# A change to a kernel

A Trainium2 kernel in raw Bass. Each change is traced through the code before it is run; then its result is given, and at the end why.

## The inputs

From the reference program:

~~~python
D_MODEL = 1024
BATCH = 1
SEQ = 256
DEPTH = 2
DEC_BATCH = 8
DEC_SEQ = 1
PAST_LEN = 2048
PAGE_SIZE = 128
N_EVEN = (DEPTH + 1) // 2
N_ODD = DEPTH // 2
MIX_A = D_MODEL // 2
MIX_B = D_MODEL - MIX_A
HG_HEAD_DIM = 128
HG_HEADS = MIX_A // HG_HEAD_DIM
GDN_HEAD_DIM = 128
GDN_HEADS = MIX_B // GDN_HEAD_DIM
GDN_CONV = 4
POOL_WINDOWS = (2, 4, 8, 16)
POOL_GROUPS = len(POOL_WINDOWS)
POOL_GROUP_DIM = D_MODEL // POOL_GROUPS
POOL_BUF = max(POOL_WINDOWS) - 1
D_FF = ((8 * D_MODEL // 3 + 127) // 128) * 128
IN_EVEN = 4 * MIX_A + 4 * MIX_B + 2 * GDN_HEADS
HG_CHUNK = 32
GDN_CHUNK = 64
EPS = 1e-6
kernel_name = 'hybrid_hgrn2_gdn_pool_decoder_step'
~~~

The reference program's inputs, by name, type and shape:

~~~text
x_prompt: float32 [1, 256, 1024]
x_sample: float32 [8, 1, 1024]
state_hgrn: float32 [1, 8, 4, 128, 128]
state_gdn: float32 [1, 8, 4, 128, 128]
state_gdn_conv: float32 [1, 8, 3, 1536]
state_pool: float32 [1, 8, 15, 1024]
hgrn_lb: float32 [1, 512]
w_in_even: float32 [1, 1024, 4104]
hgrn_norm_w: float32 [1, 128]
gdn_conv_w: float32 [1, 4, 1536]
gdn_a_log: float32 [1, 4]
gdn_dt_bias: float32 [1, 4]
gdn_norm_w: float32 [1, 128]
w_out_even: float32 [1, 1024, 1024]
pool_w_in: float32 [1, 1024, 1024]
pool_w_group: float32 [1, 4, 256, 256]
pool_scale: float32 [1, 1024]
norm_ffn1: float32 [2, 1024]
ffn1_w_gate: float32 [2, 1024, 2816]
ffn1_w_up: float32 [2, 1024, 2816]
ffn1_w_down: float32 [2, 2816, 1024]
norm_mix: float32 [2, 1024]
norm_ffn2: float32 [2, 1024]
ffn2_w_gate: float32 [2, 1024, 2816]
ffn2_w_up: float32 [2, 1024, 2816]
ffn2_w_down: float32 [2, 2816, 1024]
final_norm: float32 [1024]
~~~

## The kernel

This version passes the check below. Parts that the changes do not touch are left out, as marked.

~~~python
from contextlib import ExitStack
import numpy as np
import concourse.bass as bass
from concourse import mybir
F32 = mybir.dt.float32
F32R = mybir.dt.float32r
BF16 = mybir.dt.bfloat16
U16 = mybir.dt.uint16
ALU = mybir.AluOpType
ACT = mybir.ActivationFunctionType
P = 128
EPS = 1e-6
# ... lines 13 to 19 left out
HEADS, DH = 4, 128
# ... lines 21 to 32 left out
READ = {1: 4, 2: 5, 4: 6, 5: 7}
# ... lines 34 to 47 left out
def build(nc, A, O_):
# ... lines 49 to 55 left out
    with ctx:
# ... lines 57 to 138 left out
        KV3 = sb("KV3", [P, 2, 3, 32])
        KM = sb("KM", [96, HEADS, P], F32R)
        VM = sb("VM", [96, NSAMP, P], F32R)
        fold = sb("fold", [P, 32])
        headm = sb("headm", [96, HEADS])
# ... lines 144 to 152 left out
        ps = ctx.enter_context(nc.psum_tensor("ps", [P, 8, 512], F32))
# ... lines 154 to 168 left out
        def st(name):
            if name not in stage_sem:
                stage_sem[name] = sem(name)
            return stage_sem[name]
        PROW = VN[:, 0:2, :].rearrange("p i n -> p (i n)")[:, 0:KD * 23]
        block = ctx.enter_context(nc.Block())
        rstd2 = rstd[:, :].unsqueeze(1).broadcast_to([P, 2, TOK])
# ... lines 176 to 208 left out
        def both(a, step, l, mixed=False):
# ... lines 210 to 272 left out
        def even_scalar(act, tick, link, norm, root):
# ... lines 274 to 277 left out
            def tap0(c0):
                act.wait_ge(p_ready, c0 // 2 + 2 if c0 == 8 else (2 if c0 == 4 else 4))
                for c in range(c0, c0 + 4):
                    w = C_CONV + (CONV - 1) * CT + c
                    ins = A.activation(conv_acc(c), PT[:, 16 + c, 0:PROMPT], ACT.Identity, scale=par[:, w:w + 1])
# ... lines 283 to 285 left out
            slots(2, 6)
            tap0(4)
            slots(6, 7)
            act.wait_ge(st("gate_rows"), 1)
            A.activation(GB[:, 6, :], GB[:, 7, :], ACT.Sigmoid).then_inc(st("gate_act"), 1)
            link(A.activation(GB[:, 1, :], GB[:, 0, :], ACT.Abs))
            link(A.activation(GB[:, 3, :], GB[:, 1, :], ACT.Exp, scale=-1.0))
            slots(7, 8)
            A.activation(ab8[:, 2:3], ab8[:, 1:2], ACT.Exp)
            A.activation(GB[:, 4, :], GB[:, 3, :], ACT.Ln, bias=1.0).then_inc(st("gate_act"), 1)
            slots(8, 10)
            tap0(0)
            slots(10, 14)
            tap0(8)
            act.wait_ge(st("conv"), 1)
            for g in range(2):
                for c in range(CH):
                    A.activation(C[:, 4 * g:4 * g + 4, c * P:(c + 1) * P], conv_sums(g, c), ACT.Silu)
            A.activation(C[:, 0:8, PROMPT:TOK], C[:, 0:8, PROMPT:TOK], ACT.Silu).then_inc(st("conv_silu"), 1)
            slots(14, 15)
            act.wait_ge(st("tok_T"), 1)
            A.copy(SMALL[:, 0:32], ps[:, 6, 0:32]).then_inc(st("gb_tok"), 1)
            act.wait_ge(st("conv_silu"), 1)
            A.activation(hn[:, :, :], C[:, 0:8, :], ACT.Square).then_inc(st("norm_sq"), 1)
            slots(15, 16)
            act.wait_ge(st("gb_rows_mm"), 1)
            A.activation(SMALL[:, 96:128], ps[:, 7, 0:32], ACT.Exp)
            A.copy(SMALL[:, 128:160], ps[:, 7, 32:64]).then_inc(st("bs"), 1)
            act.wait_ge(st("cum_mm"), 2)
            A.activation(QE[:, :, :], psA[:, 4:8, :], ACT.Exp)
            A.activation(SMALL[:, 64:68], psA[:, 0:4, P - 1], ACT.Exp)
            A.activation(SMALL[:, 68:72], psA[:, 4:8, 0], ACT.Exp).then_inc(st("ebl"), 1)
            slots(16, 18)
            act.wait_ge(st("ncum"), 1)
            A.activation(SMALL[:, 48:56], SMALL[:, 40:48], ACT.Exp, scale=-1.0).then_inc(st("ebt"), 1)
            act.wait_ge(st("dec_diff"), 1)
            A.activation(DEC[:, :, :], DEC[:, :, :], ACT.Exp).then_inc(st("dec_exp"), 1)
            act.wait_ge(st("norm_ss"), 1)
            A.activation(RN[:, 0:HALF], ps[:, 7, 0:HALF], ACT.Sqrt, bias=eps[:, 0:1]).then_inc(st("norm_root"), 1)
            slots(18, 22)
            act.wait_ge(st("conv"), 2)
            for c in range(CH):
                A.activation(C[:, 8:12, c * P:(c + 1) * P], conv_sums(2, c), ACT.Silu)
            A.activation(C[:, 8:12, PROMPT:TOK], C[:, 8:12, PROMPT:TOK], ACT.Silu).then_inc(st("conv_silu"), 1)
            def decay_state(j):
                act.wait_ge(st(f"samp_in{j if j < 6 else j - 6}"), 16 if j < 6 else 32)
                h = j % 4
                for b in range(NSAMP):
                    col = SMALL[:, 96 + 8 * h + b:97 + 8 * h + b] if j < 4 else GG[:, h, PROMPT + b:PROMPT + b + 1]
                    ins = A.activation(SV(j)[:, b, :], SV(j)[:, b, :], ACT.Identity, scale=col)
                ins.then_inc(st("samp_dec"), 1)
            act.wait_ge(st("bs"), 1)
            for j in range(4):
                decay_state(j)
                slots(22 + j, 23 + j)
            act.wait_ge(p_ready, 10)
            act.wait_ge(st("conv"), 2)
            act.wait_ge(st("crow"), 1)
            qa, fa = PT[:, 0:4, :], PT[:, 4:8, :]
            qpv = QP.rearrange("p (h t) -> p h t", h=4)
            ksv = KS.rearrange("p (h t) -> p h t", h=4)
            A.activation(GG[:, :, :], fa, ACT.Sigmoid).then_inc(st("hg_g"), 1)
            A.activation(ksv, fa[:, :, 0:PROMPT], ACT.Sigmoid, scale=-1.0)
            A.activation(SMALL[:, 192:224].rearrange("p (h b) -> p h b", h=4), fa[:, :, PROMPT:TOK],
                         ACT.Sigmoid, scale=-1.0)
            slots(26, 27)
            act.wait_ge(st("tiles_T"), 1)
            A.copy(VT[:, :, :], psB).then_inc(st("tiles_copied"), 1)
            slots(27, 28)
            A.activation(qpv, qa[:, :, 0:PROMPT], ACT.Silu)
            A.activation(SMALL[:, 224:256].rearrange("p (h b) -> p h b", h=4), qa[:, :, PROMPT:TOK],
                         ACT.Silu).then_inc(st("hg_in"), 1)
            slots(28, 30)
            act.wait_ge(st("samp_read"), 1)
            A.copy(READS, ps[:, 6, :]).then_inc(st("read_rows"), 1)
            slots(30, 31)
            act.wait_ge(st("tiles_T"), 3)
            act.wait_ge(st("hg_in"), 1)
            A.copy(HVT, psD).then_inc(st("tiles_copied"), 1)
            act.wait_ge(st("samp_vn"), 1)
# ... lines 366 to 371 stand in the diff
                act.wait_ge(st("samp_read"), y + 2)
                A.copy(HREADS[y], ps[:, 7, 0:128]).then_inc(st("read_rows"), 1)
            for l in range(1, LEVELS):
                act.wait_ge(st("inv_x"), l)
                if l == 1:
                    act.wait_ge(st("inv"), 1)
                A.copy(X, psX).then_inc(st("inv_xc"), 1)
                if l > 1:
                    act.wait_ge(st("inv_u"), l - 1)
                    for side, bank in ((0, psV), (1, psT)):
                        if l < LEVELS - 1:
                            ins = A.copy(tiles(UP, l, side), tiles(bank, l, side))
                        else:
                            ins = A.copy(U[:, 4 * side:4 * side + 4, :], bank)
                    ins.then_inc(st("inv"), 1)
                if l == 3:
                    act.wait_ge(p_ready, 16)
                    gates[0]()
                if l == 1:
                    act.wait_ge(st("kv3"), 1)
                    A.copy(KVH[:, 0, :], SMALL[:, 192:224])
                    A.copy(KVH[:, 1, :].rearrange("p (h b) -> p h b", h=4), PT[:, 8:12, PROMPT:TOK])\
                        .then_inc(st("kv_hi"), 1)
                if l == LEVELS - 1:
                    gates[1]()
                    read_rows(1)
                    act.wait_ge(st("gates"), 1)
                    A.activation(PT[:, 12:16, :], PT[:, 12:16, :], ACT.Identity, scale=par[:, C_HGN:C_HGN + 1])
                    A.activation(PT[:, 28:32, :], PT[:, 28:32, :], ACT.Identity, scale=par[:, C_GDN:C_GDN + 1])\
                        .then_inc(st("gates"), 1)
                if l in READ:
                    decay_state(READ[l])
                if l == 4:
                    read_rows(0)
            act.wait_ge(st("s1_mm"), 1)
            A.copy(S1[:, :, :], psA[:, 0:4, :]).then_inc(st("s1"), 1)
            act.wait_ge(st("tiles_T"), 5)
            A.copy(HKT, psC).then_inc(st("tiles_copied"), 1)
            act.wait_ge(st("hs_mm"), 1)
            A.copy(HS1, ps[:, 2, :]).then_inc(st("hs1"), 1)
            A.activation(RN2[0:1, 0:1], eps[0:1, 0:1], ACT.Sqrt)
            act.wait_ge(st("ho_mm"), 1)
            act.wait_ge(st("norm_ss"), 1)
            A.activation(hn[:, 0:4, 0:PROMPT], psC.rearrange("p (h c) t -> p h (c t)", h=4), ACT.Square)
            act.wait_ge(st("so"), 2)
            A.activation(hn[:, 0:4, PROMPT:TOK], O[:, 0:4, PROMPT:TOK], ACT.Square).then_inc(st("norm_sq"), 1)
            act.wait_ge(st("norm_ss"), 2)
            act.wait_ge(st("qk_n"), 2)
            A.activation(RN[:, 0:HALF], ps[:, 2, 0:HALF], ACT.Sqrt, bias=eps[:, 0:1], scale=1.0 / DH).then_inc(st("norm_root"), 1)
            samples_stored(act, (4, 5))
            def round_o(tiles):
                for k in tiles:
                    act.wait_ge(st("o_norm"), k + 1)
                    A.copy(x_hi[:, k, :], O[:, k, :]).then_inc(st("o_hi"), 1)
            round_o(range(2))
            act.wait_ge(st("o_mm"), 1)
            for c in range(CH):
                A.activation(hn[:, 4:8, c * P:(c + 1) * P], psA[:, 4 * c:4 * c + 4, :], ACT.Square)
            A.activation(hn[:, 4:8, PROMPT:TOK], O[:, 4:8, PROMPT:TOK], ACT.Square).then_inc(st("norm_sq"), 1)
            round_o(range(2, 4))
            act.wait_ge(st("norm_ss"), 3)
            A.activation(RN2[:, 0:HALF], ps[:, 6, 0:HALF], ACT.Sqrt, bias=eps[:, 0:1], scale=1.0 / DH).then_inc(st("norm_root"), 1)
            tick(S_WOUT)
            round_o(range(4, KD))
            for q in range(8):
                if q:
                    tick(S_WOUT + q)
                if q in (3, 4):
                    norm(2, range(2 * q - 6, 2 * q - 4))
            norm(2, range(4, 8))
        def odd_scalar(act, tick, norm, root):
            tick(S_PIN)
            root(4)
            for q in range(1, 4):
                tick(S_PIN + q)
            for q in range(4, 8):
                tick(S_PIN + q)
            norm(5, range(4))
            tick(S_FFN[3])
            norm(5, range(4, KD))
        @block.scalar
        def _(act):
# ... lines 454 to 470 left out
            def scaled(n, d):
                out = parts(n)[0][:, d, :] if n < 6 else XH[:, d * TOK:(d + 1) * TOK]
                nc.scalar.activation(out, x[:, d, :], ACT.Identity,
                                     scale=par[:, 8 * n + d:8 * n + d + 1]).then_inc(xwhi_done, 1)
# ... lines 475 to 540 left out
            nc.scalar.activation(seed[:, :], eps[:, 0:1], ACT.Identity)
# ... lines 542 to 585 left out
            for c in range(CH):
                act.wait_ge(st("y_T"), 2 * c + 1)
                nc.scalar.activation(PTf[:, c * D:c * D + 512], ps[:, 2 + 2 * c, :], ACT.Identity,
                                     scale=rinv[:, c:c + 1]).then_inc(st("y_ok0"), 1)
# ... lines 590 to 593 left out
        def even_vector(dve, tick, link, residual, weighted, root_inverse):
# ... lines 595 to 622 left out
            V.tensor_tensor(WAB[:, :, 0:8], WAB[:, :, 0:8], par[:, 8:16].unsqueeze(2).broadcast_to([P, KD, 8]), ALU.mult)\
# ... lines 624 to 658 left out
            def wall(j):
                return par[:, C_CONV + j * CT:C_CONV + (j + 1) * CT].unsqueeze(2).broadcast_to([P, CT, NSAMP])
# ... lines 661 to 673 left out
            for y in range(2):
                ins = V.tensor_tensor(SMALL[0:8, 256 + 32 * y:288 + 32 * y].rearrange("p (h b) -> p h b", h=4),
                                      GB[:, 5 + y, PROMPT:TOK].unsqueeze(1).broadcast_to([8, 4, NSAMP]),
                                      ident[0:8, 4 * y:4 * y + 4].unsqueeze(2).broadcast_to([8, 4, NSAMP]), ALU.mult)
# ... lines 678 to 684 left out
            slots(15, 16)
            evacuate(7)
            link(tap(8, 1))
            tap(8, 0).then_inc(st("conv"), 1)
            dve.wait_ge(st("gb_tok"), 1)
            tokv = SMALL[:, 0:32].rearrange("p (c y j) -> p c y j", c=2, y=2)
            beta = SMALL[:, 56:64]
            V.tensor_copy(beta.rearrange("p (c h) -> p c h", c=2), tokv[:, :, 1, 4:8])
            link(V.tensor_scalar(SMALL[:, 72:80].rearrange("p (c h) -> p c h", c=2), tokv[:, :, 1, 4:8], -1.0,
                                 None, ALU.mult))
            dve.wait_ge(st("cum_mm"), 1)
            V.tensor_scalar(SMALL[:, 40:48], ps[:, 6, 32:40], -1.0, None, ALU.mult).then_inc(st("ncum"), 1)
            dve.wait_ge(st("ncum"), 1)
            dve.wait_ge(st("ebl"), 1)
            dve.wait_ge(st("conv_silu"), 1)
            for i in range(8):
                ins = V.tensor_scalar(DEC[:, i, :], psA[:, i, :], SMALL[:, 40 + i:41 + i], 0.0, ALU.add, ALU.min)
            ins.then_inc(st("dec_diff"), 1)
            slots(16, 18)
            dve.wait_ge(st("norm_root"), 1)
            link(V.reciprocal(RN[:, 0:HALF], RN[:, 0:HALF]))
            V.tensor_scalar(RN[:, 0:HALF], RN[:, 0:HALF], qscale[:, 0:1], None, ALU.mult).then_inc(st("norm_r"), 1)
            slots(18, 19)
            for y, t0 in ((0, 4), (1, 0)):
                dve.wait_ge(st("norm_bc"), y + 1)
                V.tensor_tensor(C[:, t0:t0 + 4, :], C[:, t0:t0 + 4, :], ps[:, 4:8, 0:TOK], ALU.mult)\
                    .then_inc(st("qk_n"), 1)
                slots(19 + y, 20 + y)
            dve.wait_ge(st("dec_exp"), 1)
            V.tensor_copy(SMALL[:, 80:84], DEC[:, 0:4, P - 1])
            link(V.tensor_copy(SMALL[:, 84:88], DEC[:, 4:8, 0]))
            def by_chunk(a):
                return a[:, :, :].rearrange("p (c h) n -> p c h n", c=CH)
            def masks(a):
                return a[:, :, :].unsqueeze(2).broadcast_to([P, CH, 4, P])
            link(V.tensor_tensor(by_chunk(AT), by_chunk(DEC), masks(strict),
                                 ALU.mult))
            link(V.tensor_tensor(by_chunk(DEC), by_chunk(DEC), masks(causal),
                                 ALU.mult))
            slots(21, 24)
            dve.wait_ge(st("gram_mm"), 1)
            for i in range(8):
                ins = V.scalar_tensor_tensor(AT[:, i, :], psA[:, i, :], SMALL[:, 72 + i:73 + i], AT[:, i, :],
                                             ALU.mult, ALU.mult)
            link(ins)
            V.tensor_tensor(AT[:, 0:4, :], AT[:, 0:4, :], AT[:, 4:8, :], ALU.add).then_inc(st("gdn_in"), 1)
            slots(24, 25)
            dve.wait_ge(st("gram_mm"), 2)
            V.tensor_tensor(DEC[:, :, :], DEC[:, :, :], psB, ALU.mult).then_inc(st("gdn_in"), 1)
            slots(25, 26)
            dve.wait_ge(st("ebl"), 1)
            dve.wait_ge(st("qk_n"), 2)
            V.tensor_tensor(QE[:, :, :], QE[:, :, :], C[:, 0:4, P:2 * P], ALU.mult).then_inc(st("gdn_in"), 1)
            smp = slice(PROMPT, TOK)
            def hb(ap):
                return ap.rearrange("p (h b) -> p h b", h=4)
            vn, kq, tmp2 = WV[:, 0, :], WV[:, 1, :], WV[:, 2, :]
            V.tensor_tensor(hb(kq), C[:, 4:8, smp], C[:, 0:4, smp], ALU.mult).then_inc(st("samp_kq"), 1)
            dve.wait_ge(st("qk_zero"), 1)
            for bh in range(2):
                for y in range(2):
                    ins = V.tensor_copy(QK4[:, :, bh, :, 2 * bh + y],
                                        C[:, 4 * y:4 * y + 4, PROMPT + 4 * bh:PROMPT + 4 * bh + 4])
            ins.then_inc(st("qk4"), 1)
            rd = ps[:, 6, :].rearrange("p (h bl m) -> p h bl m", h=4, bl=4)[:, :, :, 0:4]\
                .rearrange("p h bl (bh y) -> p h bh bl y", bh=2)
            rdq = SMALL[:, 352:384]
            def hbb(ap):
                return ap.rearrange("p h (bh bl) -> p h bh bl", bh=2)
            def kv_parts(y, keys, values):
                dve.wait_ge(st("kv_hi"), y + 1)
                if y:
                    dve.wait_ge(st("kv_T"), 1)
                hi = KVH[:, :, :].bitcast(F32)
                k3, v3 = KV3[:, 0], KV3[:, 1]
                V.tensor_copy(k3[:, 0:2, :], hi[:, 0, :].unsqueeze(1).broadcast_to([P, 2, 32]))
                V.tensor_copy(v3[:, 0:3:2, :], hi[:, 1, :].unsqueeze(1).broadcast_to([P, 2, 32]))
                V.tensor_tensor(hb(k3[:, 2, :]), keys, hb(hi[:, 0, :]), ALU.subtract)
                V.tensor_tensor(hb(v3[:, 1, :]), values, hb(hi[:, 1, :]), ALU.subtract).then_inc(st("kv3"), 1)
            def kv_rows(y):
# ... lines 765 to 772 stand in the diff
            idb = ident[:, :].unsqueeze(1).broadcast_to([P, 8, P])
            def mask(m, n=4):
                return lvl[:, m, :].bitcast(U16).unsqueeze(1).broadcast_to([P, n, P])
            def halves(m, l, side, n=4):
                return half_cols(lvl[:, m, :].bitcast(U16), l, side).unsqueeze(1).broadcast_to([P, n, P >> (l + 1), 1 << l])
            def parts_of(bank, l):
                v = bank.rearrange("p h (c j r) -> p h c j r", c=CH, r=1 << l)
                return v[:, :, 0], v[:, :, 1]
            def merge(a, l, bank):
                c0, c1 = parts_of(bank, l)
                V.copy_predicated(tiles(a[:, 4:8, :], l, 0), halves(LEVELS + l, l, 0), c0)
                return V.copy_predicated(tiles(a[:, 0:4, :], l, 1), halves(l, l, 1), c1)
            def merge_att(l):
                return V.copy_predicated(tiles(ATT, l, 1),
                                         halves(l, l, 1, 8),
                                         tiles(psC, l, 1))
            dve.wait_ge(st("conv_rows_out"), 16)
            V.tensor_copy(T[:, :, :], idb)
            slots(26, 27)
            link(V.tensor_copy(UP, idb[:, 0:4, :]))
            slots(27, 28)
            dve.wait_ge(st("gdn_in"), 1)
            for side, m in ((0, LEVELS), (1, 0)):
                ins = V.copy_predicated(tiles(UP, 1, side), halves(m, 1, side), tiles(AT[:, 0:4, :], 1, side))
            ins.then_inc(st("inv"), 1)
            slots(28, 29)
            dve.wait_ge(st("tiles_T"), 2)
            V.copy_predicated(T[:, 4:8, :], mask(LEVELS), psX)
            V.copy_predicated(T[:, 0:4, :], mask(0), psX).then_inc(st("inv_tc"), 1)
            slots(29, 30)
            dve.wait_ge(st("hg_in"), 1)
            link(V.tensor_scalar(SMALL[:, 224:256], SMALL[:, 224:256], DH ** -0.5, None, ALU.mult))
            V.tensor_tensor(WV[:, 3, :], SMALL[:, 192:224], SMALL[:, 224:256], ALU.mult).then_inc(st("samp_kq"), 1)
            link(V.scalar_tensor_tensor(QG.rearrange("p (h t) -> p h t", h=4), QP.rearrange("p (h t) -> p h t", h=4),
                                        DH ** -0.5, GG[:, :, 0:PROMPT], ALU.mult, ALU.mult))
            V.tensor_scalar(QP, QP, DH ** -0.5, None, ALU.mult).then_inc(st("hg_q"), 1)
            dve.wait_ge(st("qk_zero"), 2)
            hq = SMALL[:, 224:256].rearrange("p (y z bh bl) -> p y z bh bl", y=2, z=2, bh=2)
            for z in range(2):
                for bh in range(2):
                    ins = V.tensor_copy(HQ4[:, :, z, bh, :, 2 * z + bh], hq[:, :, z, bh, :])
            ins.then_inc(st("qk4"), 1)
            rdh = SMALL[:, 256:288].rearrange("p (y z bh bl) -> p y z bh bl", y=2, z=2, bh=2)
            def read_columns(y):
                dve.wait_ge(st("read_T"), y + 2)
                V.tensor_copy(rdh[:, y].rearrange("p z bh bl -> p (z bh) bl"),
                              ps[:, 7, 256 + 128 * y:384 + 128 * y].rearrange("p (bl m) -> p m bl", bl=4)[:, 0:4, :])\
                    .then_inc(st("qk4"), 1)
            evacuate(14)
            V.memset(ATT[:, :, :], 0.0).then_inc(st("hg_merge"), 1)
            dve.wait_ge(st("read_T"), 1)
            V.tensor_copy(hbb(hb(rdq)), rd[:, :, :, :, 0])
            link(V.tensor_tensor(hbb(hb(tmp2)), hbb(C[:, 8:12, smp]), rd[:, :, :, :, 1], ALU.subtract))
            V.tensor_tensor(vn, tmp2, SMALL[:, 128:160], ALU.mult).then_inc(st("samp_vn"), 1)
            kv_parts(0, C[:, 4:8, smp], hb(vn))
            g = GG[:, :, 0:PROMPT]
            def level_update(l):
                half = 1 << l
                n = 1024 // (2 * half)
                if l == 0:
                    gv = g.rearrange("p h (j two) -> p h j two", two=2)
                    lb, rb = gv[:, :, :, 0], gv[:, :, :, 1]
                    q4 = QG.rearrange("p (h j two) -> p h j two", h=4, two=2)[:, :, :, 1]
                    k4 = KS.rearrange("p (h j two) -> p h j two", h=4, two=2)[:, :, :, 0]
                else:
                    tv = total(l - 1).rearrange("p (j two) -> p j two", two=2)
                    q4 = QG.rearrange("p (j two r) -> p j two r", two=2, r=half)[:, :, 1, :]
                    k4 = KS.rearrange("p (j two r) -> p j two r", two=2, r=half)[:, :, 0, :]
                    lb = tv[:, :, 0].unsqueeze(2).broadcast_to([P, n, half])
                    rb = tv[:, :, 1].unsqueeze(2).broadcast_to([P, n, half])
                V.tensor_tensor(k4, k4, rb, ALU.mult).then_inc(st("hg_k"), 1)
                V.tensor_tensor(q4, q4, lb, ALU.mult).then_inc(st("hg_lvl"), 1)
            def new_state(j):
                dve.wait_ge(st("samp_dec"), j + 1)
                dve.wait_ge(st("samp_outer"), j + 1)
                V.tensor_tensor(SV(j), SV(j), psD, ALU.add).then_inc(st("samp_new"), 1)
            kv_rows(0)
            evacuate(15)
            for r in range(LEVELS + 1):
                if 1 <= r < LEVELS:
# ... lines 853 to 860 left out
                if r == LEVELS:
                    dve.wait_ge(st("tiles_T"), 4)
                    read_columns(1)
                    V.tensor_tensor(KT[:, :, :], psA, SMALL[:, 80:88].unsqueeze(2).broadcast_to([P, 8, P]), ALU.mult)\
                        .then_inc(st("kt"), 1)
                    dve.wait_ge(st("vn_mm"), 1)
                    V.tensor_tensor(VN[:, 0:4, :], psB[:, 0:4, :], beta[:, 0:4].unsqueeze(2).broadcast_to([P, 4, P]),
# ... lines 868 to 895 left out
            totc = total(LEVELS - 1).rearrange("p (h c) -> p h c", h=4)[:, :, 1:2].broadcast_to([P, 4, P])
# ... lines 897 to 899 left out
            link(V.tensor_tensor(VN[:, 4:8, :], psA[:, 4:8, :],
                                 SMALL[:, 52:56].unsqueeze(2).broadcast_to([P, 4, P]), ALU.mult))
            V.tensor_tensor(VT[:, 4:8, :], VT[:, 4:8, :], VN[:, 4:8, :], ALU.subtract).then_inc(st("rhs1"), 1)
            dve.wait_ge(st("s1"), 1)
            V.tensor_tensor(S2[:, :, :], S1[:, :, :], SMALL[:, 68:72].unsqueeze(2).broadcast_to([P, 4, P]), ALU.mult)
# ... lines 905 to 909 left out
            V.tensor_tensor(VN[:, 4:8, :], psB[:, 0:4, :], beta[:, 4:8].unsqueeze(2).broadcast_to([P, 4, P]), ALU.mult)\
# ... lines 911 to 970 left out
        def odd_vector(dve, tick, link, residual, root_inverse):
# ... lines 972 to 982 left out
            V.tensor_tensor(SMALL[:, 64:128].rearrange("p (g n) -> p g n", g=4), ps[:, 1, 0:64].rearrange("p (g n) -> p g n", g=4),
                            cnt[:, :, 15:16].broadcast_to([P, 4, 16]), ALU.mult).then_inc(st("hist_sums"), 1)
            end = PAD + PROMPT
            for m, gi in enumerate(GROUPS):
# ... lines 987 to 1007 left out
                V.tensor_tensor(out[:, :, 0:16], win[:, :, 0:16],
                                cnt[:, gi, :].unsqueeze(1).broadcast_to([P, 2, 16]), ALU.mult)
# ... lines 1010 to 1020 left out
        def _(dve):
# ... lines 1022 to 1033 left out
            def residual(scale, ended, n=None, tiles=range(KD)):
                for z in tiles:
                    d = tile_of(n, z)
                    dve.wait_ge(*ended(d))
                    sc = scale if isinstance(scale, float) else scale[:, d:d + 1]
# ... lines 1039 to 1114 left out
            def constants():
# ... lines 1116 to 1120 left out
                nc.vector.tensor_tensor(headm[:, :], f3[:, :, 0], f3[:, :, 1], ALU.add)
                link(nc.vector.tensor_tensor(diagm[:, :], f3[:, 0, :], f3[:, 1, :], ALU.add))
                for b in range(2, NSAMP):
                    if b < 4:
                        nc.vector.tensor_tensor(diagm[:, :], diagm[:, :], f3[:, b, :], ALU.add)
                    ins = nc.vector.tensor_tensor(headm[:, :], headm[:, :], f3[:, :, b], ALU.add)
# ... lines 1127 to 1182 left out
            nc.vector.tensor_tensor(PTf[:, 2 * D:2 * D + KD * NSAMP].rearrange("p (k b) -> p k b", k=KD),
                                    XH[:, :].rearrange("p (k t) -> p k t", k=KD)[:, :, PROMPT:TOK],
                                    rsam[:, :].unsqueeze(1).broadcast_to([P, KD, NSAMP]), ALU.mult).then_inc(st("y_ok1"), 1)
        def even_tensor(pe, mm, three, blk_slot, first_slots, xw_slot):
            tr = nc.tensor.transpose
# ... lines 1188 to 1201 left out
            for k in range(KD):
                j = 32 * (k % 4)
                ins = mm(ps[j:j + 32, 7, 0:TOK], WAB[:, k, :], x[:, k, :], start=k < 4, stop=k > 3)
            ins.then_inc(st("gb_mm"), 1)
            slots(4, 6)
            def rows_of(g):
                return part_sel[:, 24 - 8 * g:56 - 8 * g]
            pe.wait_ge(st("consts"), 2)
            pe.wait_ge(st("gb_parts"), 1)
            mm(ps[0:8, 7, 0:TOK], fold[:, 0:8], RN2[:, :], start=True, stop=True).then_inc(st("gb_mm"), 1)
            slots(6, 14)
            slots(14, 16)
            pe.wait_ge(st("gate_act"), 1)
            pe.wait_ge(st("gate_rows"), 2)
            for c in range(2):
                for y, row in ((0, 5), (1, 6)):
                    ins = tr(ps[:, 6, 16 * c + 8 * y:16 * c + 8 * y + 8], GB[:, row, c * P:(c + 1) * P], ident[0:8, 0:8])
            ins.then_inc(st("tok_T"), 1)
            pe.wait_ge(st("gate_rows"), 3)
            mm(ps[:, 7, 0:64], ones[0:8, :], SMALL[0:8, 256:320], start=True, stop=True).then_inc(st("gb_rows_mm"), 1)
            slots(16, 17)
            pe.wait_ge(st("gb_tok"), 1)
            gt = SMALL[:, 0:32].rearrange("p (c y j) -> p c y j", c=2, y=2)
            for c in range(CH):
                ins = mm(ps[:, 6, 32 + 4 * c:36 + 4 * c], causal[:, c, :], gt[:, c, 0, 0:4], start=True, stop=True)
            ins.then_inc(st("cum_mm"), 1)
            for i, (c, h) in enumerate(ch):
                ins = mm(psA[:, i, :], gt[:, c, 0, h:h + 1].broadcast_to([P, P]), causal[:, c, :], start=True, stop=True)
            ins.then_inc(st("cum_mm"), 1)
            pe.wait_ge(st("norm_sq"), 1)
            pe.wait_ge(st("consts"), 4)
            pe.wait_ge(st("bs"), 1)
            for y in range(2):
                for i in range(2):
                    for h in range(4):
                        ins = mm(ps[32 * h:32 * h + 32, 7, 0:HALF], rows_of(2 * y + i),
                                 hn[:, 4 * y + h, i * HALF:(i + 1) * HALF], start=y + i == 0, stop=y + i == 2)
            ins.then_inc(st("norm_ss"), 1)
            slots(17, 20)
            pe.wait_ge(st("norm_r"), 1)
            pe.wait_ge(st("dec_diff"), 1)
            pe.wait_ge(st("ebl"), 1)
            pe.wait_ge(st("ncum"), 1)
            for y, t0 in ((0, 4), (1, 0)):
                if y:
                    pe.wait_ge(st("qk_n"), 1)
                for h in range(4):
                    rows = slice(32 * h, 32 * h + 32)
                    for i in range(2):
                        one = 32 * h + 4 * t0 + 8 * i
                        ins = mm(ps[:, 4 + h, i * HALF:(i + 1) * HALF], ident[rows, one:one + 1].broadcast_to([32, P]),
                                 RN[rows, 0:HALF], start=True, stop=True)
                ins.then_inc(st("norm_bc"), 1)
                slots(20 + y, 21 + y)
            pe.wait_ge(st("qk_n"), 2)
            for i, (c, h) in enumerate(ch):
                kk = C[:, 4 + h, c * P:(c + 1) * P]
                ins = mm(psA[:, i, :], kk, kk, start=True, stop=True)
            ins.then_inc(st("gram_mm"), 1)
            for i, (c, h) in enumerate(ch):
                ins = mm(psB[:, i, :], C[:, 4 + h, c * P:(c + 1) * P], C[:, h, c * P:(c + 1) * P], start=True,
                         stop=True)
            ins.then_inc(st("gram_mm"), 1)
            slots(22, 26)
            pe.wait_ge(st("gdn_in"), 2)
            pe.wait_ge(st("conv_silu"), 2)
            for i, (c, h) in enumerate(ch):
                ins = tr(psB[:, i, :], C[:, 8 + h, c * P:(c + 1) * P], ident[:, :])
            ins.then_inc(st("tiles_T"), 1)
            slots(26, 27)
            pe.wait_ge(st("gdn_in"), 1)
            for i in range(8):
                ins = tr(psA[:, i, :], AT[:, i, :], ident[:, :])
            ins.then_inc(st("tiles_T"), 1)
            def key_query(y):
                pe.wait_ge(st("samp_kq"), y + 1)
                mm(ps[:, 7, 128 + 32 * y:160 + 32 * y], ones[:, :], WV[:, 1 + 2 * y, :], start=True, stop=True)\
                    .then_inc(st("samp_kq_mm"), 1)
            def kv_rows(y):
                pe.wait_ge(st("kv3"), y + 1)
# ... lines 1282 to 1288 stand in the diff
            pe.wait_ge(st("tiles_copied"), 1)
            key_query(0)
            slots(28, 29)
            pe.wait_ge(st("samp_dec"), 4)
            pe.wait_ge(st("qk4"), 1)
            for h in range(4):
                for bh in range(2):
                    for bl in range(4):
                        ins = mm(ps[32 * bl:32 * bl + 4, 6, h * P:(h + 1) * P], QK4[:, h, bh, bl, :],
                                 SV(h)[:, 4 * bh + bl, :], start=bh == 0, stop=bh == 1)
            ins.then_inc(st("samp_read"), 1)
            slots(29, 30)
            pe.wait_ge(st("read_rows"), 1)
            for h in range(4):
                ins = tr(ps[:, 6, h * P:(h + 1) * P], READS[:, h * P:(h + 1) * P], ident[:, :])
            ins.then_inc(st("read_T"), 1)
            slots(30, 31)
            pe.wait_ge(p_ready, 15)
            for i, (h, c) in enumerate(hc):
                ins = tr(psD[:, i, :], PT[:, 8 + h, c * P:(c + 1) * P], ident[:, :])
            ins.then_inc(st("tiles_T"), 1)
            slots(31, 32)
            kv_rows(0)
            def read_back(y):
                pe.wait_ge(st("read_rows"), y + 2)
                tr(ps[:, 7, 256 + y * P:256 + (y + 1) * P], HREADS[y], ident[:, :]).then_inc(st("read_T"), 1)
            for r in range(LEVELS + 1):
                inverse = 1 <= r < LEVELS
                if r == 1:
                    pe.wait_ge(p_ready, 16)
                if inverse:
                    pe.wait_ge(st("inv_tc"), r)
                    for h in range(4):
                        ins = mm(psX[:, h, :], AT[:, h, :], both(T[:, 4 + h, :], (1 << r) - 512, r), start=True, stop=True)
                    ins.then_inc(st("inv_x"), 1)
                if 2 <= r < LEVELS:
                    for c, bank in ((1, psV), (0, psT)):
                        for h in range(4):
                            ins = tr(bank[:, h, :], T[:, 4 * (1 - c) + h, :], ident[:, :])
                    ins.then_inc(st("inv_u"), 1)
                if r == LEVELS:
                    pe.wait_ge(st("inv"), LEVELS)
                    for i, (c, h) in enumerate(ch):
                        ins = tr(psA[:, i, :], C[:, 4 + h, c * P:(c + 1) * P], ident[:, :])
                    ins.then_inc(st("tiles_T"), 1)
                    read_back(1)
                    for h in range(4):
                        ins = mm(psB[:, h, :], U[:, 4 + h, :], VT[:, h, :], start=True, stop=True)
                    ins.then_inc(st("vn_mm"), 1)
                if r == 0:
                    pe.wait_ge(st("hg_q"), 1)
                    pe.wait_ge(st("tiles_copied"), 2)
                else:
                    pe.wait_ge(st("hg_merge"), r + 1)
                    if r > 1:
                        pe.wait_ge(st("hg_lvl"), r - 1)
                def attention(lo, hi):
                    for i in range(lo, hi):
                        ins = mm(psC[:, i, :], KS[:, i * P:(i + 1) * P], (QG if r else QP)[:, i * P:(i + 1) * P], start=True,
                                 stop=True)
                    return ins
                attention(0, 4)
                if inverse:
                    pe.wait_ge(st("inv_xc"), r)
                    pe.wait_ge(st("inv"), r)
                    for h in range(4):
                        if r < LEVELS - 1:
                            ins = mm(psT[:, h, :], UP[:, h, :], X[:, h, :], start=True, stop=True)
                        else:
                            ins = mm(psT[:, h, :], X[:, h, :], both(U[:, h, :], 512 + (1 << r), r, True), start=True,
                                     stop=True)
                    ins.then_inc(st("inv_t"), 1)
                attention(4, 8).then_inc(st("hg_att"), 1)
                if r == 5:
                    read_back(0)
                if r == 2:
                    key_query(1)
                    kv_rows(1)
                pe.wait_ge(st("kv_rows"), r // 4 + 1)
                if r in (4, 6):
                    y = r // 6
                    pe.wait_ge(st("samp_dec"), 6 + 2 * y)
                    pe.wait_ge(st("qk4"), 2 + y)
                    for z in range(2):
                        for bh in range(2):
                            for bl in range(4):
                                ins = mm(ps[32 * bl:32 * bl + 4, 7, 0:P], HQ4[:, y, z, bh, bl, :],
                                         SV(4 + 2 * y + z)[:, 4 * bh + bl, :], start=z + bh == 0, stop=z + bh == 2)
# ... lines 1377 to 1382 stand in the diff
                ins.then_inc(st("samp_outer"), 1)
            pe.wait_ge(st("kt"), 1)
            pe.wait_ge(st("vn"), 1)
            for h in range(4):
                ins = mm(psA[:, h, :], KT[:, h, :], VN[:, h, :], start=True, stop=True)
            ins.then_inc(st("s1_mm"), 1)
            pe.wait_ge(st("hg_k"), LEVELS)
            pe.wait_ge(st("hg_merge"), LEVELS + 2)
            for i in range(8):
                ins = tr(psC[:, i, :], KS[:, i * P:(i + 1) * P], ident[:, :])
            ins.then_inc(st("tiles_T"), 1)
            pe.wait_ge(st("s1"), 1)
            for h in range(4):
                ins = mm(psA[:, 4 + h, :], C[:, 4 + h, P:2 * P], S1[:, h, :], start=True, stop=True)
            ins.then_inc(st("s1_mm"), 1)
            pe.wait_ge(st("tiles_copied"), 3)
            pe.wait_ge(st("samp_new"), 8)
            for y in range(2):
                for h in range(4):
                    ins = mm(ps[:, 2 + y, h * P:(h + 1) * P], HKT[:, 2 * h + y, :], HVT[:, 2 * h + y, :], start=True,
                             stop=True)
                ins.then_inc(st("hs_mm"), 1)
            pe.wait_ge(st("rhs1"), 1)
            for h in range(4):
                ins = mm(psB[:, h, :], U[:, h, :], VT[:, 4 + h, :], start=True, stop=True)
            ins.then_inc(st("vn_mm"), 1)
            pe.wait_ge(st("hs1"), 1)
            pe.wait_ge(st("hg_lvl"), LEVELS)
            for h in range(4):
                mm(psC[:, 2 * h, :], HVT[:, 2 * h, :], ATT[:, 2 * h, :], start=True, stop=True)
                q1 = QG[:, (2 * h + 1) * P:(2 * h + 2) * P]
                mm(psC[:, 2 * h + 1, :], HS1[:, h * P:(h + 1) * P], q1, start=True, stop=False)
                ins = mm(psC[:, 2 * h + 1, :], HVT[:, 2 * h + 1, :], ATT[:, 2 * h + 1, :], start=False, stop=True)
            ins.then_inc(st("ho_mm"), 1)
            def mean_squares(y, bank):
                pe.wait_ge(st("norm_sq"), y + 2)
                for i in range(2):
                    for h in range(4):
                        ins = mm(ps[32 * h:32 * h + 32, bank, 0:HALF], rows_of(i),
                                 hn[:, 4 * y + h, i * HALF:(i + 1) * HALF], start=i == 0, stop=i == 1)
                ins.then_inc(st("norm_ss"), 1)
            def factors(y, f):
                pe.wait_ge(st("norm_r"), y + 2)
                for h in range(4):
                    rows = slice(32 * h, 32 * h + 32)
                    for i in range(2):
                        row = 32 * h + 8 * i
                        ins = mm(ps[:, 4 * y + h, i * HALF:(i + 1) * HALF], ident[rows, row:row + 1].broadcast_to([32, P]),
                                 f[rows, 0:HALF], start=True, stop=True)
                ins.then_inc(st("norm_bc"), 1)
            pe.wait_ge(st("vn"), 2)
            pe.wait_ge(st("gdn_in"), 3)
            for h in range(4):
                mm(psA[:, h, :], VN[:, h, :], DEC[:, h, :], start=True, stop=True)
            for h in range(4):
                if h == 1:
                    mean_squares(0, 2)
                mm(psA[:, 4 + h, :], S1[:, h, :], QE[:, h, ::-1], start=True, stop=False)
                ins = mm(psA[:, 4 + h, :], VN[:, 4 + h, :], DEC[:, 4 + h, ::-1], start=False, stop=True)
            ins.then_inc(st("o_mm"), 1)
            pe.wait_ge(st("hs2"), 1)
            pe.wait_ge(st("o_gated"), 1)
            factors(0, RN[:, :])
            pe.wait_ge(st("so"), 2)
            for h in range(4):
                ins = mm(psB[:, 4 + h, :], KT[:, 4 + h, :], VN[:, 4 + h, :], start=True, stop=True)
            ins.then_inc(st("s2_mm"), 1)
            for q, (n, half) in enumerate(WO):
                s = S_WOUT + q
                pe.wait_ge(lo_done, s + 1)
                if q == 0:
                    pe.wait_ge(st("o_norm"), 2)
                for k4 in range(4):
                    k = 4 * half + k4
                    if (q, k4) == (0, 1):
                        mean_squares(1, 6)
                    if (q, k4) == (1, 2):
                        pe.wait_ge(st("s2"), 1)
                        pe.wait_ge(st("o_gated"), 2)
                        factors(1, RN2[:, :])
# ... lines 1463 to 1467 left out
        def odd_tensor(pe, mm, three, first_slots, xw_slot):
            tr = nc.tensor.transpose
# ... lines 1470 to 1782 left out
_OUTS = [(1, PROMPT, D), (P, KD * NSAMP), (1, 1, HEADS, DH, DH), (1, 1, HEADS, DH, DH), (P, CT * (CONV - 1 + NSAMP)),
         (P, KD * (PBUF + NSAMP)), (1, NSAMP, HEADS, DH, DH), (1, NSAMP, HEADS, DH, DH), (1, NSAMP, CONV - 2, 3 * MIX),
# ... lines 1785 to 1817 left out
    arrays, ins, outs = {}, [], []
# ... lines 1819 to 1827 left out
~~~

## The check

Each version is built for the chip and then run in the instruction-level simulator with its race detector on. The run must end, and the outputs must be finite and agree with the reference within bounds. A version can fail by a data race, a semaphore race, a deadlock, NaN or inf, wrong values, a read of memory that it has not written, or a refusal by the build. The simulator fills memory that was never written with NaN and refuses most reads of bytes that still belong to an earlier tile.

## Change 1, to the kernel above

~~~diff
--- before.py
+++ after.py
@@ -366,6 +366,10 @@
             A.copy(KVH[:, 0, :].rearrange("p (h b) -> p h b", h=4), C[:, 4:8, PROMPT:TOK])
             A.copy(KVH[:, 1, :], WV[:, 0, :]).then_inc(st("kv_hi"), 1)
             slots(31, 32)
+            act.wait_ge(st("kv_T"), 1)
+            for h in range(HEADS):
+                ins = A.activation(KM[:, h, :], ps[0:96, 6, 256:384], ACT.Identity, scale=headm[:, h:h + 1])
+            ins.then_inc(st("km"), 1)
             gates = [lambda: A.activation(PT[:, 12:16, :], PT[:, 12:16, :], ACT.Sigmoid),
                      lambda: A.activation(PT[:, 28:32, :], PT[:, 28:32, :], ACT.Silu).then_inc(st("gates"), 1)]
             def read_rows(y):
@@ -765,8 +769,9 @@
                 dve.wait_ge(st("kv_T"), y + 1)
                 if y:
                     dve.wait_ge(st("samp_outer"), 4)
-                V.tensor_tensor(KM[:, :, :], ps[0:96, 7, 256:384].unsqueeze(1).broadcast_to([96, HEADS, P]),
-                                headm[:, :].unsqueeze(2).broadcast_to([96, HEADS, P]), ALU.mult)
+                if y:
+                    V.tensor_tensor(KM[:, :, :], ps[0:96, 7, 256:384].unsqueeze(1).broadcast_to([96, HEADS, P]),
+                                    headm[:, :].unsqueeze(2).broadcast_to([96, HEADS, P]), ALU.mult)
                 V.tensor_tensor(VM[:, :, :], ps[0:96, 7, 384:512].unsqueeze(1).broadcast_to([96, NSAMP, P]),
                                 diagm[:, :].unsqueeze(2).broadcast_to([96, NSAMP, P]), ALU.mult)\
                     .then_inc(st("kv_rows"), 1)
@@ -1282,7 +1287,7 @@
                 if y:
                     pe.wait_ge(st("kv_rows"), 1)
                 for z in range(2):
-                    ins = tr(ps[0:96, 7, 256 + 128 * z:384 + 128 * z], KV3[:, z].rearrange("p a b -> p (a b)"),
+                    ins = tr(ps[0:96, 7 if y or z else 6, 256 + 128 * z:384 + 128 * z], KV3[:, z].rearrange("p a b -> p (a b)"),
                              ident[:, :])
                 ins.then_inc(st("kv_T"), 1)
             slots(27, 28)
@@ -1377,6 +1382,8 @@
                     ins.then_inc(st("samp_read"), 1)
                 if r:
                     pe.wait_ge(st("samp_new"), r)
+                else:
+                    pe.wait_ge(st("km"), 1)
                 vm = VM[:, :, :].rearrange("p b n -> p (b n)")
                 for y in range(2):
                     ins = mm(ps[:, 2 + y, :], KM[:, r % 4, :], vm[:, 512 * y:512 * (y + 1)], start=True, stop=True)
~~~

### Trace

1. The hunks in order.
 - Scalar stream: after `slots(31, 32)`, a wait on `kv_T` >= 1, four activations from `ps[0:96, 6, 256:384]` into `KM[:, h, :]` with scale `headm[:, h:h + 1]`, and one increment of a new semaphore `km`.
 - Vector `kv_rows(y)`: the `KM` product runs only for y = 1. `VM` is unchanged.
 - Tensor `kv_rows(y)`: the key transpose (z = 0) for y = 0 goes to bank 6, columns 256:384. All others stay in bank 7.
 - Tensor loop: at r = 0 there is a new wait `km` >= 1 before the outer products.

2. Index check of the transposes.
 - y=0, z=0: bank 6, 256:384. y=0, z=1: bank 7, 384:512.
 - y=1: bank 7, 256:384 and 384:512.
 - Readers: scalar reads bank 6 at 256:384 for the first keys, vector reads bank 7 at 384:512 for both `VM` builds, and vector reads bank 7 at 256:384 for y = 1. Each reader matches its writer, 96 partitions each.

3. Values. The old product was `KM[p,h,n] = ps[p,n] * headm[p,h]`, by two broadcasts. The new one takes h = 0..3 and multiplies `ps[p,n]` by the per-partition scalar `headm[p,h]`, which is the same product. Rows 0..95 are all written, so `KM` holds four complete [96, 128] slabs. Identity computes scale times input plus bias, and the bias here is the default, as in `tap0`.

4. Operand legality. The input is PSUM fp32, the scale is a [96, 1] fp32 column in SBUF, and the output is SBUF `F32R`. Everything starts at partition 0. ScalarE may read PSUM at element alignment. `KM` is still written by an engine instruction at its own `F32R` dtype before the matmul reads it. This closes.

5. Who wrote `headm` before the scalar engine reads it? Vector's `constants()` builds `headm` and `diagm` together. The call site is left out. The old first read of `headm` was vector's `kv_rows(0)`, so that read alone does not show it written before `samp_vn`. The tensor engine waits `consts` >= 4 before `norm_ss`, which points to the constants being complete long before. Scalar then waits `norm_ss`, and later `samp_vn` from vector, whose queue is FIFO. Only the unseen call place remains open, and the printed waits favour an early one.

6. Does the transpose into bank 6 overwrite something live? Earlier contents: `samp_read` rows, copied by scalar to `READS`, then the `read_T` transposes. Vector reads those through `rd`: `V.tensor_copy(hbb(hb(rdq)), rd[..., 0])` and the subtract into `tmp2`. Both precede `samp_vn` and `kv_parts(0, ...)`, whose last instruction increments `kv3`. Tensor's `kv_rows(0)` begins with `pe.wait_ge(st("kv3"), y + 1)`. The subtract is also linked before `samp_vn`, and `kv_hi` needs `samp_vn`. Later uses take `rdq` from SBUF. Closed by the `kv3` wait.

7. Can a projection result sit in bank 6 while the new transpose or the scalar read uses it? The last evacuation, `evacuate(15)`, comes after vector's `kv_rows(0)`, so it could coincide. The bank map of the slots is left out.
 - `psD` matches `ps[:, 2 + y]`, as `new_state` shows, so it is banks 2 and 3. Its transposes are issued between slots 30 and 31.
 - Bank 6 holds the `read_T` rows, and bank 7 the key-query sums, while those slots run. Tensor issues slot 30 right after `read_T`, and no printed wait there covers vector's `rd` reads.
 - A last block in bank 6 would therefore already destroy live rows in the passing kernel. `pe.wait_ge(p_ready, 16)` at r = 1, just before `psX` is written, fits a last block in the `psA` banks.
 The printed order speaks against an overlap in bank 6.

8. Who writes bank 6 next? `psB` seems to cover banks 6 and 7: tensor waits `tiles_copied` >= 1 (the `psB` copy) before touching bank 7. One of `psT` or `psV` may lie in bank 6.
 - r = 0: only attention into `psC` and the outer products into banks 2 and 3.
 - r = 1: `psT` is written after `pe.wait_ge(st("inv_xc"), r)`. `inv_xc` comes from scalar's `A.copy(X, psX)`, which follows the four new activations in a strict FIFO queue. The tensor engine has also waited `km` >= 1 at r = 0.
 - r = 2: `psV` and `psT` come later still.
 `km` closes every later write of bank 6, `mean_squares(1, 6)` included.

9. Bank collisions during the scalar read. The scalar reads are in bank 6. Vector's `VM` product reads bank 7, and tensor is in `psC` or stopped at the r = 0 wait. Different banks may be accessed at once. Splitting keys and values over two banks is what lets scalar and vector run together. In bank 7, the vector read for y = 0 is now narrower than before.

10. `KM` reads and rewrites.
 - r = 0: the tensor engine waits `kv_rows` >= 1 (for `VM`) and `km` >= 1 (for `KM`), then reads `KM[:, 0, :]`. The `km` increment is on the h = 3 activation, the last of four in FIFO order.
 - r = 1, 2, 3: these read `KM[:, 1..3, :]`; the earlier `km` wait on the same queue still covers them.
 - r = 4: `kv_rows` >= r // 4 + 1 = 2, so the vector rewrite has completed. That increment is on `VM`, behind the `KM` product.
 - The rewrite waits `samp_outer` >= 4, so the matmuls of r = 0..3 have finished. Since the r = 0 matmul came after `km`, the vector write is also ordered after scalar's writes.
 - r = 6, 7: `r // 4 + 1` is 2, unchanged.

11. Second transpose into bank 7, y = 1: tensor waits `kv3` >= 2 and `kv_rows` >= 1. The latter still follows vector's `VM` read of 384:512. Columns 256:384 have no reader for y = 0 any more. `read_back(0)` at r = 5 comes after the `kv_rows` >= 2 wait of r = 4, so `KM` for y = 1 has been read from there.

12. Deadlock. Scalar waits `kv_T` >= 1, which needs tensor past slot 31 and `kv3` = 1.
 - `kv3` = 1 needs `kv_hi` = 1, issued by scalar before the new wait, plus `samp_vn`, which is vector's own.
 - Tensor's slot 31 needs scalar's `slots(28, 30)`, also placed before the new wait. `p_ready` 15 comes from `evacuate(14)`, ahead of `kv_parts` on vector.
 - Tensor's `psD` transposes precede `kv_rows(0)`, and `tiles_copied` 2 is given by scalar earlier.
 - At r = 0 tensor waits `km`, which needs only `kv_T` = 1, already issued. Vector already had the same `kv_T` wait before its loop.
 No cycle closes.

13. Semaphore races. `km` has one increment, by one engine, and one wait. `kv_T` goes 1 then 2, both from tensor. The second needs `kv_hi` = 2, which scalar issues only at l = 1, after its `kv_T` >= 1 wait, so that wait is met by the first increment. `st("km")` creates its semaphore on first use.

14. Weighing. No printed line gives a fault. The riskiest new access is the key transpose into bank 6 with scalar's read of it: `kv3` >= 1 closes it against vector's `rd` reads, and `km` >= 1 against later writes. What stays open is the left-out slot bank map and the place of the `constants()` call, and both lean towards safety. The forecast is a pass.

Verdict before the run: it passes the check (chance of passing: 87 in 100).

### Result

The version passed the check. It also gave the right result on a Trainium2 chip.

## Why change 1 passed

A near version failed with a data race:

~~~text
PsumBankConflict: PSUM bank conflict (core 0): Activation READ(ps) and the earlier DVE READ(ps) both use PSUM bank 7, partitions 0-31, and nothing orders them: the earlier instruction is DVE instruction #351 and engine Activation is only synchronized with DVE instructions through #350.
Prior Instruction I-2842 : DVE TensorTensor wait:S[kv_T]>=1 out=[dt.float32r@VM_set:[[1024, 96], [1, 1024]]] in=[dt.float32@ps_set+3968:[[4096, 96], [0, 8], [1, 128]], dt.float32@diagm_set:[[8, 96], [1, 8], [0, 128]]] op=AluOpType.mult  update:S[kv_rows]++1
[cut]
~~~

From that version to this one:

~~~diff
--- before.py
+++ after.py
@@ -369,5 +369,5 @@
             act.wait_ge(st("kv_T"), 1)
             for h in range(HEADS):
-                ins = A.activation(KM[:, h, :], ps[0:96, 7, 256:384], ACT.Identity, scale=headm[:, h:h + 1])
+                ins = A.activation(KM[:, h, :], ps[0:96, 6, 256:384], ACT.Identity, scale=headm[:, h:h + 1])
             ins.then_inc(st("km"), 1)
             gates = [lambda: A.activation(PT[:, 12:16, :], PT[:, 12:16, :], ACT.Sigmoid),
@@ -1288,5 +1288,5 @@
                     pe.wait_ge(st("kv_rows"), 1)
                 for z in range(2):
-                    ins = tr(ps[0:96, 7, 256 + 128 * z:384 + 128 * z], KV3[:, z].rearrange("p a b -> p (a b)"),
+                    ins = tr(ps[0:96, 7 if y or z else 6, 256 + 128 * z:384 + 128 * z], KV3[:, z].rearrange("p a b -> p (a b)"),
                              ident[:, :])
                 ins.then_inc(st("kv_T"), 1)
~~~

The riskiest spot is the window after `kv_T` reaches 1. Scalar then reads the transposed keys while vector builds `VM` from `ps[0:96, 7, 384:512]`; both wait only on `kv_T`, and nothing orders the two reads.

The line that keeps this right is the transpose target `7 if y or z else 6`, matched by scalar's `ps[0:96, 6, 256:384]`. With both in bank 7 the near version failed. Its message names the DVE `VM_set` product at `ps_set+3968` (7 × 512 + 384 = 3968) and an Activation READ of bank 7, partitions 0-31. Likely that is the first of the four `KM` activations, whose instruction the message does not print.

The deciding rule is in the message and in the Trainium skill's PSUM page: two engines may not access one bank and quadrant at once, read against read and disjoint columns included. Before the change vector made both products, so one queue made both reads.

Bank 6 is free of its old contents there: tensor's `pe.wait_ge(st("kv3"), y + 1)` follows vector's `rd` reads. `km` >= 1 at r = 0 holds back tensor's later writes and covers `KM`; for y = 1, `samp_outer` >= 4 orders vector's rewrite of `KM` after the first four outer products.

The trace in hindsight. The forecast was right. Step 9 decided it: scalar in bank 6, vector in bank 7. Steps 6, 8 and 10 close the other sides. Step 5 (where `constants()` is called), step 7 (the bank map of the slots), step 8 (that `psB` "seems to cover banks 6 and 7") and parts of step 12 (`slots`, and that `evacuate(14)` gives `p_ready` 15) rested on left-out lines. The pass with the race detector on shows no unordered access or unwritten read from those doubts in the simulated run; the correct chip run is separate evidence. Whether the near version errs on a chip was not run.

To carry over. When one of two PSUM reads moves from one engine to another, check whether both stay in one bank and quadrant with no wait between them: read against read conflicts too, so order them or put the sources in different banks, and then check what that other bank still held.
